# A change to a kernel

A Trainium2 kernel in raw Bass. Each change is traced through the code before it is run; then its result is given, and at the end why.

## The inputs

From the reference program:

~~~python
D_MODEL = 1024
BATCH = 1
SEQ = 256
DEPTH = 2
CHUNK = 64
N_A_LAYERS = max(1, DEPTH // 2)
N_B_LAYERS = DEPTH - N_A_LAYERS
GLA_HEADS = 4
GLA_DK = D_MODEL // 2 // GLA_HEADS
GLA_DV = D_MODEL // GLA_HEADS
GLA_GATE_RANK = 16
GLA_GATE_TAU = 16.0
GLA_HK = GLA_HEADS * GLA_DK
GLA_HV = GLA_HEADS * GLA_DV
GLA_IN = 2 * GLA_HK + 2 * GLA_HV + GLA_GATE_RANK
DIFF_HEADS = 8
DIFF_DH = D_MODEL // (2 * DIFF_HEADS)
DIFF_DV = 2 * DIFF_DH
DIFF_QK = DIFF_HEADS * DIFF_DH
Q_BLOCK = 128
REL_BUCKETS = 32
REL_MAX_DIST = 128
MOE_GROUPS = 4
MOE_EXPERTS_PER_GROUP = 4
MOE_EXPERTS = MOE_GROUPS * MOE_EXPERTS_PER_GROUP
MOE_TOPK = 2
MOE_FF = D_MODEL // 2
DEEPNORM_ALPHA = (2.0 * DEPTH) ** 0.25
DEEPNORM_BETA = (8.0 * DEPTH) ** -0.25
LN_EPS = 1e-5
NEG_INF = -1e30
D_CONV = 256
CONV_GROUPS = 4
CONV_WIDTH = 3
D_GMLP = 256
GMLP_HEADS = 4
GMLP_HEAD_DIM = D_GMLP // GMLP_HEADS
GMLP_CHUNK = 128
HEAD_DIM = 64
NSA_HEADS = 8
NSA_KV_HEADS = 2
NSA_GROUP = NSA_HEADS // NSA_KV_HEADS
def setup_inputs(seed=0):
    out = dict(first_inputs(seed))
    for name, value in second_inputs(seed + 1).items():
        if name != "x":
            out[name + "_2"] = value
    return out
def setup_inputs(seed=0):
    import zlib
    import numpy as np
    out = dict(_drawn_inputs(seed))
    spreads = {}
    factors = {'b_lam_k1': 8.0, 'b_lam_q2': 8.0, 'b_g_sub': 3.939, 'ck_b1_2': 2.935}
    for name, (base, spread) in spreads.items():
        noise = np.random.default_rng([zlib.crc32(name.encode()), seed]).standard_normal(out[name].shape)
        drawn = base * np.exp(spread * noise) if base else spread * noise
        out[name] = jnp.asarray(drawn.astype(out[name].dtype))
    for name, factor in factors.items():
        out[name] = (out[name] * factor).astype(out[name].dtype)
    return out
~~~

## The kernel

This version passes the check below. Parts that the changes do not touch are left out, as marked.

~~~python
import concourse.bass as bass
from concourse import mybir
from contextlib import ExitStack, contextmanager
import math
D = 1024
FF = 2816
CAP = 128
ALPHA = 4.0 ** 0.25
EPS = 1e-5
NEG = -1e30
C_ID, C_J, C_M, C_CAUS, C_VIS, C_TRI, C_OH, C_SEL, C_CADD, C_CMUL, C_I4, C_ONE = (
    0, 128, 256, 384, 512, 640, 768, 1152, 1154, 1186, 1218, 1222)
C_LT = 1224
C_ALL1 = 1352
C_IOTA = 1480
C_OWN = 1608
C_N = 1616
# ... lines 18 to 49 left out
    def then_inc(self, sem, by):
        return self
def nothing(*a, **k):
    return Nothing()
class Lane:
# ... lines 55 to 58 left out
    def wait_ge(self, sem, value):
        if self.e is not None and self.met.get(sem, 0) < value:
            self.met[sem] = value
            self.e.wait_ge(sem, value)
# ... lines 63 to 100 left out
def build(nc, A, cst_d, out):
# ... lines 102 to 112 left out
    def at_(name, shape, dt, off):
        return nc.alloc_sbuf_tensor_at(name, shape, dt, offset=off)
# ... lines 115 to 118 left out
    NR, NS = 7, 4
# ... lines 120 to 124 left out
    BIG = 45056
    big_o = take(BIG)
    sh_o = take(8192)
    gb_o = take(8192)
    B_o = take(8192)
# ... lines 130 to 133 left out
    X = at_("X", [128, 2, 1024], f32, X_o)
    Y = at_("Y", [128, 2, 1024], f32, Y_o)
    XTh = at_("XTh", [128, 8, 256], f32r, XT_o)
    XTl = at_("XTl", [128, 8, 256], f32r, XT_o + 8192)
    hTh = at_("hTh", [128, 22, 256], f32r, big_o)
    hTl = at_("hTl", [128, 22, 256], f32r, big_o + 22528)
    sg = at_("sg", [128, 2, 512], f32, sh_o)
    hd = at_("hd", [128, 2, 512], f32, sh_o + 4096)
    gb = at_("gb", [128, 2, 1024], f32, gb_o)
    cst = at_("cst", [128, C_N], f32, cst_o)
# ... lines 144 to 148 left out
    class Area:
        def __init__(self, suffix=""):
            self.o, self.suffix = big_o, suffix
        def __call__(self, name, shape):
# ... lines 153 to 157 left out
            assert self.o <= big_o + BIG, (name, self.o - big_o)
# ... lines 159 to 173 left out
    comb = small("comb", [128, 2, 16])
# ... lines 175 to 178 left out
    rank = small("rank", [128, 3, 4])
    rest = small("rest", [128, 2, 4])
    gm = small("gm", [128, 2, 4])
    cw_ = small("cwt", [128, 16])
    flag = small("flag", [1, 1], i32)
    fmax = small("fmax", [1, 1])
# ... lines 185 to 193 stand in the diff
        return ctx.enter_context(nc.semaphore(name))
    unit_used = semaphore("unit_used")
    pe_done = semaphore("pe_done")
    act_done = semaphore("act_done")
    dve_done = semaphore("dve_done")
# ... lines 199 to 203 left out
    landed = {n: semaphore(f"landed_{n}") for n in (
        "x0", "x1", "x", "cst", "rel", "lam", "gs", "w2", "bg", "gn", "line", "H", "gb", "rw", "pein", "mx", "out")}
    count, point, final = {}, {}, {}
    def tick(sem, *name, by=1):
        count[sem] = count.get(sem, 0) + by
        if name:
            point[name] = (sem, count[sem])
        return by
    def on(*name):
        return final.get(name, (None, 0)) if not final else final[name]
    def own(sem):
        return (sem, count.get(sem, 0))
    where, tenant, held, turn = {}, {}, set(), [0]
    def bank(pe, *name, hold=False):
        for _ in range(8):
            b = turn[0] % 8
            turn[0] += 1
            if b not in held:
                break
        else:
            raise RuntimeError("no bank")
        if b in tenant:
            pe.wait_ge(*on("free", *tenant[b]))
        tenant[b] = name
        where[name] = b
        if hold:
            held.add(b)
        return b
    def free(sem, *name):
        point[("free", *name)] = own(sem)
# ... lines 234 to 269 left out
        for hf in range(2):
# ... lines 271 to 317 left out
    def round_units(act, upto):
        while rounded[0] < min(upto + 1, NU):
# ... lines 320 to 322 left out
            if i >= NS:
                act.wait_ge(*on("used", i - NS))
            act.activation(Whi[:, i % NS, 0:m * n], raw[:, i % NR, 0:m * n], ACT.Copy).then_inc(
                w_rounded, tick(w_rounded, "rounded", i))
            rounded[0] += 1
    def rest_units(dve, upto):
        while rested[0] < min(upto + 1, NU):
            i = rested[0]
            _, m, n, _, _ = units[i]
            h = Whi[:, i % NS, 0:m * n]
            if i not in pool_units:
                dve.wait_ge(*on("rounded", i))
                dve.tensor_tensor(Wlo[:, i % NR, 0:m * n], raw[:, i % NR, 0:m * n], h.bitcast(f32),
                                  ALU.subtract).then_inc(w_rest, tick(w_rest, "rest", i))
            rested[0] += 1
    def rest_unit_pool(pool, i):
        if i < NU:
            _, m, n, _, _ = units[i]
            pool.wait_ge(*on("rounded", i))
            pool.tensor_tensor(Wlo[:, i % NR, 0:m * n], raw[:, i % NR, 0:m * n],
                               Whi[:, i % NS, 0:m * n].bitcast(f32),
                               ALU.subtract).then_inc(w_rest_pool, tick(w_rest_pool, "rest", i))
# ... lines 345 to 382 left out
    def job_act(act, name, evac, nt=2, skew=False, hold=0, after=False):
# ... lines 384 to 397 left out
    def job_dve(dve, name, evac, nt=2, skew=False, hold=0, after=False):
        gs_ = groups(name, skew, hold)
        for z, group in enumerate(gs_):
            rest_units(dve, group[-1])
            for t in range(nt):
                if t == 0:
                    yield z - 0.5
                if z == len(gs_) - 1 and evac:
                    evac(t, where[(name, t)])
            ahead = not hold or z < len(gs_) - 1
            if ahead and not after:
                rest_units(dve, group[-1] + NS)
            yield z
            if ahead and after:
                rest_units(dve, group[-1] + NS)
# ... lines 413 to 451 left out
    def turn_pe(pe, name, blocks):
# ... lines 453 to 455 left out
        x.then_inc(pe_done, tick(pe_done, *name))
    def turned(name, n):
        return PS[where[name]][:, 0:n * 128].rearrange("p (k n) -> p k n", n=128)
    def split_act(act, name, dst, src):
        act.wait_ge(*on(*name))
        act.activation(dst, src, ACT.Copy).then_inc(act_done, tick(act_done, "hi", *name))
    def split_dve(dve, name, dst, src, high):
        dve.wait_ge(*on("hi", *name))
        dve.tensor_tensor(dst, src, high.bitcast(f32), ALU.subtract).then_inc(
            dve_done, tick(dve_done, "lo", *name))
        free(dve_done, *name)
    def cols(k0, m, t):
        return slice(None), slice(k0, k0 + m), slice(t * 128, t * 128 + 128)
    xs = at_("xs", [128, 2, 8, 128], f32, Y_o)
    def x_in_act(act, t):
        act.wait_ge(*on("landed", f"x{t}"))
        for g in range(2):
            act.activation(XTh[cols(4 * g, 4, t)], xs[:, t, 4 * g:4 * g + 4, :], ACT.Copy).then_inc(
                act_done, tick(act_done, "hi", "xT", 0, t, g))
    def x_in_dve(dve, t):
        for g in range(2):
            c = cols(4 * g, 4, t)
            dve.wait_ge(*on("hi", "xT", 0, t, g))
            dve.tensor_tensor(XTl[c], xs[:, t, 4 * g:4 * g + 4, :], XTh[c].bitcast(f32), ALU.subtract).then_inc(
# ... lines 480 to 488 left out
    def x_turn_dve(dve, v, t):
        for g in range(2):
            n, c = ("xT", v, t, g), cols(4 * g, 4, t)
            split_dve(dve, n, XTl[c], turned(n, 4), XTh[c])
# ... lines 493 to 539 left out
        for hf in range(2):
# ... lines 541 to 550 left out
    def last_unit(v):
        return jobs[BEFORE[v]][-1]
# ... lines 553 to 573 left out
    def second_dve(dve, v):
        x_turn_dve(dve, v, 1)
        rest_units(dve, last_unit(v) + NS)
# ... lines 577 to 591 left out
        for hf in range(2):
# ... lines 593 to 595 left out
    def outer_act(act, v, name, hold=3):
# ... lines 597 to 602 left out
    def outer_dve(dve, v, name, hold=3):
# ... lines 604 to 667 left out
    def ffn_dve(dve, a, l, v, split=True):
# ... lines 669 to 688 left out
        for hf in range(2):
            name = ("fdown", a, l, hf)
            def evac(t, b):
                sum_half_dve(dve, v, t, hf, b, (name, t), product(name, t))
                if (t, hf) != (1, 1):
                    stats_dve(dve, t, hf)
                if hf == 1:
                    sum_done_dve(dve, v, t, split)
# ... lines 697 to 731 left out
    def gla_pe(pe):
# ... lines 733 to 740 left out
        def q_turn():
            pe.wait_ge(*on("landed", "cst"))
            for g in range(2):
# ... lines 744 to 749 left out
                x.then_inc(pe_done, tick(pe_done, "gqT", g))
        def decays():
# ... lines 752 to 757 left out
            x.then_inc(pe_done, tick(pe_done, "dec"))
            for t in range(2):
                b = bank(pe, "after", t)
                pe.matmul(PS[b][:, :], cst[:, C_M:C_M + 128], la[:, t, :], start=True, stop=True).then_inc(
                    pe_done, tick(pe_done, "after", t))
        def update(c):
            t, p0 = c // 2, 64 * (c % 2)
            pr = slice(p0, p0 + 64)
            for g in range(2):
# ... lines 767 to 773 left out
                x.then_inc(pe_done, tick(pe_done, "update", c, g))
        def read(t):
            for g in range(2):
# ... lines 777 to 786 left out
                x.then_inc(pe_done, tick(pe_done, "read", t, g))
        def line():
            b = bank(pe, "line_mm")
            pe.wait_ge(*on("landed", "rel"))
            pe.matmul(PS[b][0:8, 0:384], rel[:, :], cst[0:32, C_OH:C_OH + 384], start=True, stop=True).then_inc(
# ... lines 792 to 795 left out
        def o_ready(pe, k, t):
            if k % 4 == 0:
                pe.wait_ge(*on("lo", "goT", k // 4, t))
# ... lines 799 to 832 left out
    def gla_act(act):
        def evac(name, key, c, func=ACT.Copy, scale=1.0):
            def f(t, b):
                act.wait_ge(*product(name, t))
                act.activation(gP[:, t, c:c + 512], PS[b][:, :], func, scale=scale).then_inc(
                    act_done, tick(act_done, *key, t))
                free(act_done, name, t)
            return f
        def gates():
# ... lines 842 to 847 left out
            for t in range(2):
                act.wait_ge(*own(act_done))
                act.activation(kd[:, t, :], kd[:, t, :], ACT.Ln, bias=cst[:, C_ONE:C_ONE + 1]).then_inc(
                    act_done, tick(act_done, "log1p", t))
        def q_turned():
            for g in range(2):
                act.wait_ge(*on("gqT", g))
                act.activation(gqT[:, 2 * g:2 * g + 2, :],
                               PS[where[("gqT", g)]][:, :].rearrange("p (h n) -> p h n", n=256),
                               ACT.Copy).then_inc(act_done, tick(act_done, "gqTs", g))
# ... lines 858 to 868 left out
        def read(t):
            for g in range(2):
# ... lines 871 to 877 left out
                act.activation(Y[:, t, g * 512:(g + 1) * 512], PS[b][:, :], ACT.Copy).then_inc(
                    act_done, tick(act_done, "go", t, g))
                free(act_done, "read", t, g)
        def line():
            act.wait_ge(*on("line_mm"))
            act.activation(ln[:, :], PS[where[("line_mm",)]][0:8, 0:384], ACT.Copy).then_inc(
# ... lines 884 to 897 left out
        act.activation(lrT[:, :], PS[where[("gla", "lr")]][0:16, 0:256], ACT.Copy).then_inc(
            act_done, tick(act_done, "lrT"))
        free(act_done, "gla", "lr")
        act.wait_ge(*on("landed", "cst"))
        act.activation(idr[:, :], cst[:, C_ID:C_ID + 128], ACT.Copy).then_inc(act_done, tick(act_done))
        act.activation(mkr[:, :], cst[:, C_CAUS:C_CAUS + 128], ACT.Copy).then_inc(act_done, tick(act_done, "mask"))
# ... lines 904 to 927 left out
    def gla_dve(dve):
# ... lines 929 to 935 left out
        def gates():
            for t in range(2):
                dve.wait_ge(*on("log1p", t))
                dve.scalar_tensor_tensor(la[:, t, :], la[:, t, :], 0.0, kd[:, t, :], ALU.min, ALU.subtract).then_inc(
# ... lines 940 to 981 left out
        def out_turn(g, t):
            n, c = ("goT", g, t), cols(4 * g, 4, t)
            split_dve(dve, n, XTl[c], turned(n, 4), XTh[c])
        def run(n):
            return job_dve(dve, ("gla", n), None, after=True)
        x_in_dve(dve, 0)
        rest_units(dve, 3)
        x_in_dve(dve, 1)
        rest_units(dve, 7)
# ... lines 991 to 995 left out
        for z in run("v1"):
            pass
# ... lines 998 to 1030 left out
    def router_act(act, l):
        act.wait_ge(*on("rw", l))
        act.activation(rwh[:, :, :], rw[:, :, :], ACT.Copy).then_inc(act_done, tick(act_done, "router_hi", l))
    def router_dve(dve, l):
# ... lines 1035 to 1040 stand in the diff
        js = jobs[name]
        bs = [bank(pe, name, t, hold=True) for t in range(2)]
        def logits(t):
            for g in range(2):
                pe.wait_ge(*on("lo", "xT", v, t, g))
            first = True
            for k in range(8):
                for a, w in ((XTh, rwh), (XTh, rwl), (XTl, rwh)):
                    x = pe.matmul(PS[b][:, 32 * t:32 * t + 20], a[:, k, t * 128:(t + 1) * 128], w[:, k, :],
                                  start=first, stop=(k == 7 and a is XTl))
                    first = False
            x.then_inc(pe_done, tick(pe_done, "logits_mm", l))
        def gate(u, t):
            use_unit(pe, js[u], t, bs[t], xt_h, xt_l, ready, 0, 7)
        def ranks():
            b = bank(pe, "ranks", l)
            lt, a1 = cst[:, C_LT:C_LT + 128], cst[:, C_ALL1:C_ALL1 + 128]
# ... lines 1058 to 1062 left out
            pe.matmul(PS[b][:, 8:12], a1, oh[:, 1, :], start=False, stop=True).then_inc(
                pe_done, tick(pe_done, "ranks", l))
# ... lines 1065 to 1072 left out
        ranks()
        gate(1, 1)
        held.difference_update(bs)
    def first_gate_pe(pe, P, l):
# ... lines 1077 to 1083 stand in the diff
        act.activation(sg[:, 0, :], PS[where["first", l]][:, :], ACT.Copy).then_inc(
            act_done, tick(act_done, P.name, "sg", 0, 0))
        free(act_done, "first", l)
    def g_(i):
        return gx[:, i, :]
    def gb_(i):
        return bc(gx[:, i, 0:1], (1, 2), (0, 4))
# ... lines 1091 to 1097 stand in the diff
        act.activation(g_(5), g_(5), ACT.Exp).then_inc(act_done, tick(act_done, "top_exp", l))
        round_units(act, js[0] + NS)
        for t in range(2):
            act.wait_ge(*product(name, t))
            act.activation(sg[:, t, :], PS[where[name, t]][:, :], ACT.Silu).then_inc(
                act_done, tick(act_done, "silu", l, t))
            free(act_done, name, t)
    def first_max(dve, dst, src, tmp, mx, *name):
        dve.wait_ge(*own(dve_done))
        dve.tensor_reduce(mx, src, AX.X, ALU.max).then_inc(dve_done, tick(dve_done))
# ... lines 1108 to 1110 left out
        dve.tensor_tensor(tmp, tmp, bc(cst[:, C_I4:C_I4 + 1], (0, 2), (1, 4)), ALU.mult).then_inc(
            dve_done, tick(dve_done))
        dve.wait_ge(*own(dve_done))
        dve.tensor_reduce(gx[:, 7, :], tmp, AX.X, ALU.max).then_inc(dve_done, tick(dve_done))
        dve.wait_ge(*own(dve_done))
# ... lines 1116 to 1122 stand in the diff
        dve.wait_ge(*on("logits_mm", l))
        dve.wait_ge(*on("rw", l))
        dve.tensor_tensor(lg[:, :, :],
                          PS[where[("logits", l)]][:, 0:64].rearrange("p (t n) -> p t n", n=32)[:, :, 0:20],
# ... lines 1127 to 1129 left out
        dve.tensor_tensor(ex, L4, gb_(0), ALU.subtract).then_inc(dve_done, tick(dve_done, "group_gap", l))
# ... lines 1131 to 1136 left out
        dve.tensor_reduce(el, bc(pk_[:, 0, 0:1], (16, 2), (1, 4), (4, 4)), AX.X, ALU.add).then_inc(
# ... lines 1138 to 1140 left out
        dve.tensor_reduce(g_(2), ex, AX.X, ALU.add).then_inc(dve_done, tick(dve_done))
# ... lines 1142 to 1145 left out
        dve.tensor_tensor(g_(5), g_(4), g_(3), ALU.subtract).then_inc(dve_done, tick(dve_done, "top_gap", l))
        dve.wait_ge(*on("ranks", l))
        dve.tensor_copy(rank[:, :, :], PS[where[("ranks", l)]][:, 0:12].rearrange("p (t g) -> p t g", g=4)
                        ).then_inc(dve_done, tick(dve_done))
        free(dve_done, "ranks", l)
        dve.wait_ge(*own(dve_done))
        dve.tensor_scalar(gm[:, :, :], rank[:, 0:2, :], float(CAP), None, ALU.is_lt).then_inc(dve_done, tick(dve_done))
# ... lines 1153 to 1159 stand in the diff
        dve.wait_ge(*on("top_exp", l))
        dve.scalar_tensor_tensor(g_(6), g_(5), 1.0, g_(2), ALU.add, ALU.mult).then_inc(dve_done, tick(dve_done))
        dve.wait_ge(*own(dve_done))
        dve.tensor_scalar(flag[:, :], fmax[:, :], float(CAP), None, ALU.is_gt).then_inc(
# ... lines 1164 to 1173 left out
        dve.tensor_tensor(bc(comb[:, 0, 0:1], (16, 2), (4, 4), (1, 4)), o1b, ohb, ALU.mult).then_inc(
            dve_done, tick(dve_done, "comb", l))
        rest_units(dve, jobs["gate", l, 0, 0][0] + NS)
    class Path:
        def __init__(self, name, pe, act, dve):
            self.name, self.pe, self.act, self.dve = name, pe, act, dve
    def place_dve(dve, P, g, rk, mask):
        for t in range(2):
            dve.tensor_scalar(Pm[:, t, g, :], cst[:, C_IOTA:C_IOTA + 128], rk[:, t, g:g + 1], mask[:, t, g:g + 1],
                              ALU.is_equal, ALU.mult).then_inc(P.dve, tick(P.dve, P.name, "P", g))
    def place_turn_pe(pe, P, l, g):
# ... lines 1185 to 1194 stand in the diff
        act.wait_ge(*on(P.name, "PT", g))
        act.activation(PT[:, g, :], PS[b][:, 0:256], ACT.Copy).then_inc(P.act, tick(P.act, P.name, "PTs", g))
        act.activation(cw_[:, 4 * g:4 * g + 4], PS[b][:, 256:260], ACT.Copy).then_inc(
            P.act, tick(P.act, P.name, "cw", g))
        free(P.act, P.name, "PT", g)
    def gather_pe(pe, P, g):
        pe.wait_ge(*on(P.name, "P", g))
        for kg in range(2):
            b = bank(pe, P.name, "xg", g, kg)
# ... lines 1204 to 1210 stand in the diff
        for kg in range(2):
            n = (P.name, "xg", g, kg)
            act.wait_ge(*on(*n))
            act.activation(XTh[cols(4 * kg, 4, par)], turned(n, 4), ACT.Copy).then_inc(
                P.act, tick(P.act, "hi", *n))
    def gather_dve(dve, P, g, par):
        for kg in range(2):
            n, c = (P.name, "xg", g, kg), cols(4 * kg, 4, par)
            dve.wait_ge(*on("hi", *n))
            dve.tensor_tensor(XTl[c], turned(n, 4), XTh[c].bitcast(f32), ALU.subtract).then_inc(
                P.dve, tick(P.dve, "lo", *n))
            free(P.dve, *n)
    def scatter_pe(pe, P, g, t, hf, yg):
        c = slice(hf * 512, hf * 512 + 512)
# ... lines 1225 to 1231 stand in the diff
        n = (P.name, "scat", g, t, hf)
        dve.wait_ge(*on(*n))
        dve.wait_ge(*on("y0", l))
        dve.tensor_tensor(Y[:, t, c], Y[:, t, c], PS[where[n]][:, :], ALU.add).then_inc(
            P.dve, tick(P.dve, "added", *n))
        free(P.dve, *n)
    def gate_act(act, P, g, j, b, name, done):
# ... lines 1239 to 1241 left out
        act.activation(sg[:, u, :], PS[b][:, :], ACT.Silu).then_inc(P.act, tick(P.act, P.name, "sg", g, j))
        free(P.act, *name)
    def up_dve(dve, P, g, j, b, name, done):
        u = j % 2
        dve.wait_ge(*on(P.name, "sg", g, j))
        dve.wait_ge(*done)
        dve.wait_ge(*on(P.name, "cw", g))
        dve.scalar_tensor_tensor(hd[:, u, :], sg[:, u, :], cw_[:, 4 * g + j:4 * g + j + 1], PS[b][:, :],
                                 ALU.mult, ALU.mult).then_inc(P.dve, tick(P.dve, P.name, "hd", g, j))
        free(P.dve, *name)
    def h_turn_pe(pe, P, g, j):
# ... lines 1253 to 1255 left out
        for q in range(4):
            x = pe.transpose(PS[b][:, q * 128:(q + 1) * 128], hd[:, u, q * 128:(q + 1) * 128],
                             cst[:, C_ID:C_ID + 128])
        x.then_inc(P.pe, tick(P.pe, *n))
    def h_turn_act(act, P, g, j, dst):
        n = (P.name, "hT", g, j)
        act.wait_ge(*on(*n))
        act.activation(dst, turned(n, 4), ACT.Copy).then_inc(P.act, tick(P.act, "hi", *n))
    def h_turn_dve(dve, P, g, j, dst, high):
        n = (P.name, "hT", g, j)
        dve.wait_ge(*on("hi", *n))
        dve.tensor_tensor(dst, turned(n, 4), high.bitcast(f32), ALU.subtract).then_inc(
            P.dve, tick(P.dve, "lo", *n))
        free(P.dve, *n)
    MAIN = [Path(("moe", l), pe_done, act_done, dve_done) for l in range(2)]
    OVER = [Path(("over", l), *(semaphore(f"over{l}_{e}") for e in ("pe", "act", "dve"))) for l in range(2)]
    over_landed = [semaphore(f"over{l}_landed") for l in range(2)]
    def moe_pool(pool, l, v):
        pool.wait_ge(*on("comb", l))
        for t in range(2):
            pool.tensor_scalar(Y[:, t, :], X[:, t, :], ALPHA, None, ALU.mult).then_inc(
                pool_done, tick(pool_done, "y0", l))
        overflow_pool(pool, l, pool.soon())
    def moe_pe(pe, l, v):
# ... lines 1280 to 1302 stand in the diff
                for z in job_pe(pe, ("gate", l, g, j), xh, xl, ready, 1) if g + j else ():
                    if z == 0 and j > 0:
                        h_turn_pe(pe, P, g, j - 1)
# ... lines 1306 to 1326 stand in the diff
        x_turn_pe(pe, v + 1, 0)
    def moe_act(act, l, v):
# ... lines 1329 to 1363 stand in the diff
            bias_table_act(act)
        round_units(act, last_unit(v + 1) + 2)
        x_turn_act(act, v + 1, 0)
    def moe_dve(dve, l, v):
# ... lines 1368 to 1400 stand in the diff
                            stats_dve(dve, t, 0)
        overflow_dve(dve, l, place)
        for t in range(2):
# ... lines 1404 to 1408 left out
        rest_units(dve, last_unit(v + 1) + 2)
        x_turn_dve(dve, v + 1, 0)
        norm_a_dve(dve, v + 1, 1)
        norm_b_dve(dve, v + 1, 1)
    ohTh = at_("ov_hTh", [128, 16, 128], f32r, big_o)
    ohTl = at_("ov_hTl", [128, 16, 128], f32r, big_o + 8192)
    oraw = at_("ov_raw", [128, 2048], f32, big_o + 16384)
    ohi = at_("ov_hi", [128, 2048], f32r, big_o + 24576)
    olo = at_("ov_lo", [128, 2048], f32r, big_o + 32768)
    oY = at_("ov_Y", [128, 1024], f32, big_o + 40960)
    def over_steps(l):
        for g in range(4):
# ... lines 1421 to 1426 left out
            for hf in range(2):
                for k in range(0, 16, 4):
                    yield ("down", g, hf), v[:, k:k + 4, hf * 512:hf * 512 + 512], k, 16
    def over_before(lane, l, v):
        lane.wait_ge(*on("used", last_unit(v + 1)))
        lane.wait_ge(*on(MAIN[l].name, "scat", 3, 1, 1))
        lane.wait_ge(*on("y0", l))
    def over_behind(lane, l):
        P = OVER[l]
        lane.wait_ge(*on(P.name, "yg", 3, 1))
        lane.wait_ge(*on("added", P.name, "scat", 3, 1, 1))
    V_OF = (1, 3)
    def overflow_pool(pool, l, place):
        P = OVER[l]
# ... lines 1441 to 1451 left out
    def overflow_act(act, l, place):
        P = OVER[l]
        act.wait_ge(*on("flag", l))
        met = dict(act.met)
        with act.taken(flag[0:1, 0:1], f"over{l}_act", place):
            over_before(act, l, V_OF[l])
            for i, (name, v, k, nk) in enumerate(over_steps(l)):
# ... lines 1459 to 1465 left out
                act.activation(ohi[:, :], oraw[:, :], ACT.Copy).then_inc(P.act, tick(P.act, P.name, "ohi", i))
# ... lines 1467 to 1471 left out
                if k + 4 == nk and name[0] == "down":
                    act.wait_ge(*on(P.name, "omm", i))
                    act.wait_ge(*on(P.name, "scat", g - 1, 1, 1) if g else (None, 0))
                    act.activation(oY[:, name[2] * 512:name[2] * 512 + 512],
                                   PS[where[(P.name, "out", *name)]][:, :], ACT.Copy).then_inc(
# ... lines 1477 to 1480 left out
    def overflow_dve(dve, l, place):
        P = OVER[l]
        dve.wait_ge(*on("flag", l))
        met = dict(dve.met)
        with dve.taken(flag[0:1, 0:1], f"over{l}_dve", place):
            over_before(dve, l, V_OF[l])
            for i, (name, v, k, nk) in enumerate(over_steps(l)):
# ... lines 1488 to 1494 left out
                dve.tensor_tensor(olo[:, :], oraw[:, :], ohi[:, :].bitcast(f32), ALU.subtract).then_inc(
# ... lines 1496 to 1510 left out
    def overflow_pe(pe, l, place):
        P = OVER[l]
        pe.wait_ge(*on("flag", l))
        met, kept, t0 = dict(pe.met), dict(tenant), turn[0]
        with pe.taken(flag[0:1, 0:1], f"over{l}_pe", place):
            over_before(pe, l, V_OF[l])
            held.update(where[MAIN[l].name, "scat", 3, t, 1] for t in range(2))
            for i, (name, v, k, nk) in enumerate(over_steps(l)):
                g = name[1]
                if k == 0 and name == ("gate", g, 0):
                    gather_pe(pe, P, g)
                    place_turn_pe(pe, P, l, g)
                    for kg in range(2):
                        pe.wait_ge(*on("lo", P.name, "xg", g, kg))
# ... lines 1525 to 1537 left out
                if k + 4 == nk:
                    held.discard(b)
                    if name[0] == "up":
                        h_turn_pe(pe, P, g, name[2])
                        pe.wait_ge(*on("lo", P.name, "hT", g, name[2]))
# ... lines 1543 to 1564 left out
    def bias_table_pool(pool):
        pool.wait_ge(*on("landed", "line"))
        pool.wait_ge(*on(MAIN[0].name, "hT", 3, 3))
        fetch(pool, "H", dH[:, :, :], bass.AP(hs_d, 0, [[1, 128], [384, 8], [1, 256]]))
    def bias_table_pe(pe):
        for g in range(4):
            b = bank(pe, "bias", g)
            pe.wait_ge(*on("landed", "H"))
            pe.matmul(PS[b][:, :], cst[:, C_J:C_J + 128], dH[:, 2 * g:2 * g + 2, :].rearrange("p h n -> p (h n)"),
                      start=True, stop=True).then_inc(pe_done, tick(pe_done, "bias", g))
    def bias_table_act(act):
        for g in range(4):
            act.wait_ge(*on("bias", g))
            act.activation(dB[:, 2 * g:2 * g + 2, :], PS[where["bias", g]][:, :].rearrange("p (h n) -> p h n", n=256),
                           ACT.Copy).then_inc(act_done, tick(act_done, "bias_copy"))
            free(act_done, "bias", g)
    def diff_pool(pool):
        for j in range(2):
            sv = dss[:, :, 4 * j:4 * j + 4]
            pool.wait_ge(*on("dss", j))
            pool.tensor_tensor(sv, sv, bc(cst[:, C_ONE + 1:C_ONE + 2], (0, 2), (0, 4)), ALU.pow).then_inc(
                pool_done, tick(pool_done, "drr", j))
        norm_pool(pool, 3)
    def diff_pe(pe):
        ready = x_ready(2)
        def trs():
# ... lines 1591 to 1596 left out
            x.then_inc(pe_done, tick(pe_done, "dT", 0, 0))
        def scores(h):
            pe.wait_ge(*on("dTs", 3, h // 4))
            pe.wait_ge(*on("kz"))
            for t in range(2):
# ... lines 1602 to 1606 left out
                x.then_inc(pe_done, tick(pe_done, "score", h, t))
        def flip(h):
# ... lines 1609 to 1614 left out
            x.then_inc(pe_done, tick(pe_done, "flip", h))
        def values(h):
# ... lines 1617 to 1623 left out
            x.then_inc(pe_done, tick(pe_done, "value", h))
# ... lines 1625 to 1628 left out
        def o_ready(pe, k, t):
            if k % 4 == 0:
                pe.wait_ge(*on("lo", "doT", k // 4, t))
# ... lines 1632 to 1668 left out
    def diff_act(act):
        def evac(key, c, scale=1.0):
            name = ("df", *key)
            def f(t, b):
                n = units[jobs[name][0]][2]
                act.wait_ge(*product(name, t))
                act.activation(dP[:, t, c:c + n], PS[b][:, 0:n], ACT.Copy, scale=scale).then_inc(
                    act_done, tick(act_done, "dP", *key, t))
                free(act_done, name, t)
            return f
        def part(m, j):
# ... lines 1680 to 1684 left out
            if m < 2:
                act.activation(dT[:, 4 * m + 2 * j:4 * m + 2 * j + 2, :], src, ACT.Copy, scale=0.125).then_inc(
                    act_done, tick(act_done, "dTs", m, j))
            else:
                for odd in range(2):
                    ps = slice(64 * odd, 64 * odd + 64)
# ... lines 1691 to 1770 left out
    def diff_dve(dve):
        def zeros():
            for odd in range(2):
                ps = slice(64 * (1 - odd), 64 * (1 - odd) + 64)
# ... lines 1775 to 1952 left out
        P, qT, kz = M.P, M.qT, M.kz
# ... lines 1954 to 2132 left out
    def mixer_act(act, l, v):
        M = MX[l]
        P, qT, kz = M.P, M.qT, M.kz
        def evac(n, c, func=ACT.Copy):
            name = ("mx", l, n)
            w = min(units[jobs[name][0]][2], 2560 - c)
            def f(t, b):
                act.wait_ge(*product(name, t))
                act.activation(P[:, t, c:c + w], PS[b][:, 0:w], func).then_inc(act_done, tick(act_done, "mP", l, n, t))
                if n == "kw":
                    act.activation(M.gl[:, t, :], PS[b][:, 256:280], ACT.Sigmoid).then_inc(
                        act_done, tick(act_done, "gl", l, t))
                free(act_done, name, t)
            return f
# ... lines 2147 to 2173 left out
        def keys_cmp():
            act.wait_ge(*on("kc", l))
            for g in range(2):
                ps = slice(64 * g, 64 * g + 64)
# ... lines 2178 to 2180 left out
        def k_turn():
            act.wait_ge(*on("kT", l))
            for g in range(2):
                ps = slice(64 * g, 64 * g + 64)
# ... lines 2185 to 2221 left out
        def values(i):
            g, t = ITEMS[i]
            act.wait_ge(*on("mo", l, i))
            ps = slice(64 * g, 64 * g + 64)
# ... lines 2226 to 2281 left out
    def mixer_dve(dve, l, v):
        M = MX[l]
        P = M.P
# ... lines 2285 to 2297 left out
        def windows():
            dve.wait_ge(*on("pein", l))
            for i in range(2):
                for g in range(2):
                    b = where[("window", l, i, g)]
                    dve.wait_ge(*on("window", l, i, g))
                    for l2 in range(2):
                        ps = slice(64 * l2, 64 * l2 + 64)
# ... lines 2306 to 2625 left out
~~~

## The check

Each version is built for the chip and then run in the instruction-level simulator with its race detector on. The run must end, and the outputs must be finite and agree with the reference within bounds. A version can fail by a data race, a semaphore race, a deadlock, NaN or inf, wrong values, a read of memory that it has not written, or a refusal by the build. The simulator fills memory that was never written with NaN and refuses most reads of bytes that still belong to an earlier tile. The race detector takes semaphore waits and drains, with what follows from them, as order. Queue order serves between TensorE's matmuls and transposes, except in the row-tile case below; on another engine it does not order a compute instruction's write after an earlier compute instruction's read, whatever the distance. It also counts as data races, when nothing orders them, two engines on one PSUM bank and 32-partition quadrant, reads included; two matmuls from different row tiles of one tiling mode into one bank and quadrant; and two Pool instructions in which different Q7 cores both read or both write the same 16 partitions, the cores being counted from each operand's start partition. A wait on an engine's compute instruction covers its earlier compute instructions. Most reads of SBUF or PSUM bytes last written under another tensor's name are refused, padding included.

## Change 1, to the kernel above

~~~diff
--- before.py
+++ after.py
@@ -185,9 +185,8 @@
     cw = small("cw", [128, 2, 3])
     gbs = small("gbs", [128, 4])
     b1 = small("b1", [128, 2])
-    Pm = at_("Pm", [128, 2, 4, 128], f32, B_o)
-    PT = at_("PT", [128, 4, 256], f32, B_o + 4096)
-    Yg = [at_(f"Yg{i}", [128, 1024], f32, big_o + 22528 * i + 16384) for i in range(2)]
+    Pm = at_("Pm", [128, 2, 4, 128], f32r, B_o)
+    PT = at_("PT", [128, 4, 256], f32r, B_o + 4096)
     hs_d = nc.dram_tensor("line_scratch", [8, 384], f32, kind="Internal")
     PS = [ctx.enter_context(nc.psum_tensor(f"ps{i}", [128, 512], f32)) for i in range(8)]
     def semaphore(name):
@@ -1035,6 +1034,49 @@
         dve.wait_ge(*on("router_hi", l))
         dve.tensor_tensor(rwl[:, :, :], rw[:, :, :], rwh[:, :, :].bitcast(f32), ALU.subtract).then_inc(
             dve_done, tick(dve_done, "router", l))
+    Xnh = at_("Xnh", [128, 2, 1024], f32r, big_o)
+    Xnl = at_("Xnl", [128, 2, 1024], f32r, big_o + 8192)
+    mTh = at_("mo_hTh", [128, 16, 128], f32r, big_o)
+    mTl = at_("mo_hTl", [128, 16, 128], f32r, big_o + 8192)
+    XGh = (XTh, at_("XGh", [128, 8, 256], f32r, big_o + 16384))
+    XGl = (XTl, at_("XGl", [128, 8, 256], f32r, big_o + 24576))
+    Ygh = at_("Ygh", [128, 1024], f32r, big_o + 32768)
+    Ygl = at_("Ygl", [128, 1024], f32r, big_o + 36864)
+    def x_split_act(act, l, v, t):
+        act.wait_ge(*on("x", v, t))
+        act.activation(Xnh[:, t, :], X[:, t, :], ACT.Copy).then_inc(act_done, tick(act_done, "xn_hi", l, t))
+    def x_split_dve(dve, l, t):
+        dve.wait_ge(*on("xn_hi", l, t))
+        dve.tensor_tensor(Xnl[:, t, :], X[:, t, :], Xnh[:, t, :].bitcast(f32), ALU.subtract).then_inc(
+            dve_done, tick(dve_done, "xn", l))
+    def gather_two_pe(pe, l, p):
+        P = MAIN[l]
+        pe.wait_ge(*on(P.name, "P", 2 * p + 1))
+        pe.wait_ge(*on("xn", l))
+        for kg in range(4):
+            b = bank(pe, P.name, "xg", p, kg)
+            for q in range(2):
+                k = 2 * kg + q
+                for t in range(2):
+                    for a in (Xnh, Xnl):
+                        x = pe.matmul(PS[b][:, q * 256:(q + 1) * 256], a[:, t, k * 128:(k + 1) * 128],
+                                      Pm[:, t, 2 * p:2 * p + 2, :], start=t == 0 and a is Xnh, stop=t == 1 and a is Xnl)
+            x.then_inc(pe_done, tick(pe_done, P.name, "xg", p, kg))
+    def gathered(l, p, kg):
+        return PS[where[MAIN[l].name, "xg", p, kg]][:, :].rearrange("p (k n) -> p k n", n=256)
+    def gather_two_act(act, l, p):
+        for kg in range(4):
+            n = (MAIN[l].name, "xg", p, kg)
+            act.wait_ge(*on(*n))
+            act.activation(XGh[p][:, 2 * kg:2 * kg + 2, :], gathered(l, p, kg), ACT.Copy).then_inc(
+                act_done, tick(act_done, "hi", *n))
+    def gather_two_dve(dve, l, p):
+        for kg in range(4):
+            n, k = (MAIN[l].name, "xg", p, kg), slice(2 * kg, 2 * kg + 2)
+            dve.wait_ge(*on("hi", *n))
+            dve.tensor_tensor(XGl[p][:, k, :], gathered(l, p, kg), XGh[p][:, k, :].bitcast(f32),
+                              ALU.subtract).then_inc(dve_done, tick(dve_done, "lo", *n))
+            free(dve_done, *n)
     def route_pe(pe, l, v):
         b = bank(pe, "logits", l, hold=True)
         name, ready = ("gate", l, 0, 0), x_ready(v)
@@ -1077,7 +1119,7 @@
         b = bank(pe, "first", l)
         for t in range(2):
             pe.wait_ge(*on("silu", l, t))
-            x = pe.matmul(PS[b][:, :], Pm[:, t, 0, :], sg[:, t, :], start=t == 0, stop=t == 1)
+            x = pe.matmul(PS[b][:, :], Pm[:, t, 0, :].bitcast(f32), sg[:, t, :], start=t == 0, stop=t == 1)
         x.then_inc(pe_done, tick(pe_done, "first", l))
     def first_gate_act(act, P, l):
         act.wait_ge(*on("first", l))
@@ -1091,7 +1133,9 @@
     def route_act(act, l, v):
         ex, name = o4[:, 1, :, :], ("gate", l, 0, 0)
         js = jobs[name]
+        x_split_act(act, l, v, 0)
         second_act(act, v)
+        x_split_act(act, l, v, 1)
         act.wait_ge(*on("group_gap", l))
         act.activation(ex, ex, ACT.Exp).then_inc(act_done, tick(act_done, "group_exp", l))
         act.wait_ge(*on("top_gap", l))
@@ -1116,7 +1160,10 @@
         dve.tensor_tensor(dst, tmp, bc(gx[:, 7, 0:1], (1, 2), (0, 4)), ALU.is_equal).then_inc(
             dve_done, tick(dve_done, *name))
     def route_dve(dve, l, v):
-        second_dve(dve, v)
+        x_turn_dve(dve, v, 1)
+        for t in range(2):
+            x_split_dve(dve, l, t)
+        rest_units(dve, last_unit(v) + NS - 1)
         tmp, ex, el, o1, o2 = (o4[:, i, :, :] for i in range(5))
         L4 = lg[:, :, 0:4]
         OH = oh[:, :, :]
@@ -1153,7 +1200,8 @@
         dve.wait_ge(*own(dve_done))
         dve.tensor_tensor(gm[:, :, :], gm[:, :, :], oh[:, :, :], ALU.mult).then_inc(dve_done, tick(dve_done))
         dve.wait_ge(*own(dve_done))
-        place_dve(dve, MAIN[l], 0, rank, gm)
+        for g in range(2):
+            place_dve(dve, MAIN[l], g, rank, gm)
         dve.tensor_scalar(rest[:, :, :], rank[:, 0:2, :], float(CAP), None, ALU.subtract).then_inc(
             dve_done, tick(dve_done))
         dve.tensor_reduce(fmax[:, :], rank[0:1, 2, :], AX.X, ALU.max).then_inc(dve_done, tick(dve_done))
@@ -1185,10 +1233,10 @@
         b = bank(pe, P.name, "PT", g)
         pe.wait_ge(*on(P.name, "P", g))
         for t in range(2):
-            pe.transpose(PS[b][:, t * 128:(t + 1) * 128], Pm[:, t, g, :], cst[:, C_ID:C_ID + 128])
+            pe.transpose(PS[b][:, t * 128:(t + 1) * 128], Pm[:, t, g, :].bitcast(f32), cst[:, C_ID:C_ID + 128])
         pe.wait_ge(*on("comb", l))
         for t in range(2):
-            x = pe.matmul(PS[b][:, 256:260], Pm[:, t, g, :], comb[:, t, 4 * g:4 * g + 4], start=t == 0, stop=t == 1)
+            x = pe.matmul(PS[b][:, 256:260], Pm[:, t, g, :].bitcast(f32), comb[:, t, 4 * g:4 * g + 4], start=t == 0, stop=t == 1)
         x.then_inc(P.pe, tick(P.pe, P.name, "PT", g))
     def place_turn_act(act, P, g):
         b = where[(P.name, "PT", g)]
@@ -1204,7 +1252,7 @@
             for q in range(4):
                 k = 4 * kg + q
                 for t in range(2):
-                    x = pe.matmul(PS[b][:, q * 128:(q + 1) * 128], X[:, t, k * 128:(k + 1) * 128], Pm[:, t, g, :],
+                    x = pe.matmul(PS[b][:, q * 128:(q + 1) * 128], X[:, t, k * 128:(k + 1) * 128], Pm[:, t, g, :].bitcast(f32),
                                   start=t == 0, stop=t == 1)
             x.then_inc(P.pe, tick(P.pe, P.name, "xg", g, kg))
     def gather_act(act, P, g, par):
@@ -1225,7 +1273,15 @@
         b = bank(pe, P.name, "scat", g, t, hf)
         pe.wait_ge(*on(P.name, "PTs", g))
         pe.wait_ge(*on(P.name, "yg", g, hf))
-        pe.matmul(PS[b][:, :], PT[:, g, t * 128:(t + 1) * 128], yg[:, c], start=True, stop=True).then_inc(
+        pe.matmul(PS[b][:, :], PT[:, g, t * 128:(t + 1) * 128].bitcast(f32), yg[:, c], start=True, stop=True).then_inc(
+            P.pe, tick(P.pe, P.name, "scat", g, t, hf))
+    def scatter_halves_pe(pe, P, g, t, hf):
+        c = slice(hf * 512, hf * 512 + 512)
+        b = bank(pe, P.name, "scat", g, t, hf)
+        pe.wait_ge(*on(P.name, "PTs", g))
+        pe.wait_ge(*on(P.name, "yg", g, hf))
+        pe.matmul(PS[b][:, :], PT[:, g, t * 128:(t + 1) * 128], Ygh[:, c], start=True, stop=False)
+        pe.matmul(PS[b][:, :], PT[:, g, t * 128:(t + 1) * 128], Ygl[:, c], start=False, stop=True).then_inc(
             P.pe, tick(P.pe, P.name, "scat", g, t, hf))
     def scatter_dve(dve, P, l, g, t, hf):
         c = slice(hf * 512, hf * 512 + 512)
@@ -1280,23 +1336,23 @@
         P = MAIN[l]
         place = pe.soon()
         route_pe(pe, l, v)
-        gather_pe(pe, P, 0)
+        gather_two_pe(pe, l, 0)
         first_gate_pe(pe, P, l)
         place_turn_pe(pe, P, l, 0)
         for g in range(4):
             par = g % 2
             ps = slice(par * 128, par * 128 + 128)
             def xh(k, t):
-                return XTh[:, k, ps]
+                return XGh[g // 2][:, k, ps]
             def xl(k, t):
-                return XTl[:, k, ps]
+                return XGl[g // 2][:, k, ps]
             def hh(k, t):
-                return hTh[:, k, ps]
+                return mTh[:, k, :]
             def hl(k, t):
-                return hTl[:, k, ps]
+                return mTl[:, k, :]
             def ready(pe, k, t):
-                if k % 4 == 0:
-                    pe.wait_ge(*on("lo", P.name, "xg", g, k // 4))
+                if k % 2 == 0:
+                    pe.wait_ge(*on("lo", P.name, "xg", g // 2, k // 2))
             def h_ready(pe, k, t):
                 pe.wait_ge(*on("lo", P.name, "hT", g, k // 4))
             for j in range(4):
@@ -1306,21 +1362,21 @@
                     elif z == 0 and g > 0:
                         for t in range(2):
                             for hf in range(2):
-                                scatter_pe(pe, P, g - 1, t, hf, Yg[1 - par])
+                                scatter_halves_pe(pe, P, g - 1, t, hf)
                 for z in job_pe(pe, ("up", l, g, j), xh, xl, ready, 1):
-                    pass
+                    if z + g + j == 0:
+                        gather_two_pe(pe, l, 1)
             for hf in range(2):
                 for z in job_pe(pe, ("down", l, g, hf), hh, hl, h_ready, 1, hold=int((g, hf) == (3, 1))):
                     if z == 0 and hf == 0:
                         h_turn_pe(pe, P, g, 3)
                     if z == 0 and hf == 1 and g < 3:
-                        gather_pe(pe, P, g + 1)
                         place_turn_pe(pe, P, l, g + 1)
                     if z == 0 and hf == 1 and g == 3:
                         for t in range(2):
-                            scatter_pe(pe, P, 3, t, 0, Yg[1])
+                            scatter_halves_pe(pe, P, 3, t, 0)
         for t in range(2):
-            scatter_pe(pe, P, 3, t, 1, Yg[1])
+            scatter_halves_pe(pe, P, 3, t, 1)
         overflow_pe(pe, l, place)
         if l == 0:
             bias_table_pe(pe)
@@ -1329,35 +1385,33 @@
         P = MAIN[l]
         place = act.soon()
         route_act(act, l, v)
-        gather_act(act, P, 0, 0)
+        gather_two_act(act, l, 0)
         first_gate_act(act, P, l)
         place_turn_act(act, P, 0)
         round_units(act, jobs["gate", l, 0, 0][1] + NS)
         for g in range(4):
-            par = g % 2
             for j in range(4):
                 name = ("gate", l, g, j)
                 def gate(t, b):
                     gate_act(act, P, g, j, b, (name, t), product(name, t))
                 for z in job_act(act, name, gate, 1) if g + j else ():
                     if z == 0 and j > 0:
-                        h_turn_act(act, P, g, j - 1, hTh[cols(4 * (j - 1), 4, par)])
+                        h_turn_act(act, P, g, j - 1, mTh[:, 4 * j - 4:4 * j, :])
                 for z in job_act(act, ("up", l, g, j), None, 1):
-                    pass
+                    if z + g + j == 0:
+                        gather_two_act(act, l, 1)
             for hf in range(2):
                 name = ("down", l, g, hf)
                 def evac(t, b):
                     act.wait_ge(*product(name, t))
-                    if g > 1:
-                        act.wait_ge(*on(P.name, "scat", g - 2, 1, 1))
-                    act.activation(Yg[par][:, hf * 512:hf * 512 + 512], PS[b][:, :], ACT.Copy).then_inc(
-                        act_done, tick(act_done, P.name, "yg", g, hf))
-                    free(act_done, name, t)
+                    if g > 0:
+                        act.wait_ge(*on(P.name, "scat", g - 1, 1, 1))
+                    act.activation(Ygh[:, hf * 512:hf * 512 + 512], PS[b][:, :], ACT.Copy).then_inc(
+                        act_done, tick(act_done, P.name, "yg_hi", g, hf))
                 for z in job_act(act, name, evac, 1, hold=int((g, hf) == (3, 1))):
                     if z == 0 and hf == 0:
-                        h_turn_act(act, P, g, 3, hTh[cols(12, 4, par)])
+                        h_turn_act(act, P, g, 3, mTh[:, 12:16, :])
                     if z == 0 and hf == 1 and g < 3:
-                        gather_act(act, P, g + 1, 1 - par)
                         place_turn_act(act, P, g + 1)
         overflow_act(act, l, place)
         if l == 0:
@@ -1368,33 +1422,37 @@
         P = MAIN[l]
         place = dve.soon()
         route_dve(dve, l, v)
-        gather_dve(dve, P, 0, 0)
+        gather_two_dve(dve, l, 0)
         rest_units(dve, jobs["gate", l, 0, 0][1] + NS)
-        for g in range(1, 4):
+        for g in range(2, 4):
             place_dve(dve, P, g, rank, gm)
         for g in range(4):
-            par = g % 2
             for j in range(4):
                 name = ("up", l, g, j)
                 def up(t, b):
                     up_dve(dve, P, g, j, b, (name, t), product(name, t))
                 for z in job_dve(dve, ("gate", l, g, j), None, 1) if g + j else ():
                     if z == 0 and j > 0:
-                        c = cols(4 * (j - 1), 4, par)
-                        h_turn_dve(dve, P, g, j - 1, hTl[c], hTh[c])
+                        c = slice(4 * j - 4, 4 * j)
+                        h_turn_dve(dve, P, g, j - 1, mTl[:, c, :], mTh[:, c, :])
                     elif z == 0 and g > 0:
                         for t in range(2):
                             for hf in range(2):
                                 scatter_dve(dve, P, l, g - 1, t, hf)
                 for z in job_dve(dve, name, up, 1):
-                    pass
+                    if z + g + j == 0:
+                        gather_two_dve(dve, l, 1)
             for hf in range(2):
-                for z in job_dve(dve, ("down", l, g, hf), None, 1, hold=int((g, hf) == (3, 1))):
+                name = ("down", l, g, hf)
+                def evac(t, b):
+                    c = slice(hf * 512, hf * 512 + 512)
+                    dve.wait_ge(*on(P.name, "yg_hi", g, hf))
+                    dve.tensor_tensor(Ygl[:, c], PS[b][:, :], Ygh[:, c].bitcast(f32), ALU.subtract).then_inc(
+                        dve_done, tick(dve_done, P.name, "yg", g, hf))
+                    free(dve_done, name, t)
+                for z in job_dve(dve, name, evac, 1, hold=int((g, hf) == (3, 1))):
                     if z == 0 and hf == 0:
-                        c = cols(12, 4, par)
-                        h_turn_dve(dve, P, g, 3, hTl[c], hTh[c])
-                    if z == 0 and hf == 1 and g < 3:
-                        gather_dve(dve, P, g + 1, 1 - par)
+                        h_turn_dve(dve, P, g, 3, mTl[:, 12:16, :], mTh[:, 12:16, :])
                     if z == 0 and hf == 1 and g == 3:
                         for t in range(2):
                             scatter_dve(dve, P, l, 3, t, 0)
~~~

### Trace

1. Hunks in order.
- Allocation: `Pm`, `PT` become f32r; `Yg` is removed.
- New tensors in the big area: `Xnh`, `Xnl`, `mTh`, `mTl`, `XGh[1]`, `XGl[1]`, `Ygh`, `Ygl`; new `x_split_*` and `gather_two_*`.
- `first_gate_pe`, `place_turn_pe`, `gather_pe`, `scatter_pe`: `.bitcast(f32)` on `Pm`/`PT`.
- `route_act`: two `x_split_act`. `route_dve`: two `x_split_dve`, lookahead `NS - 1`, `Pm` groups 0 and 1 placed early.
- `scatter_halves_pe`: two matmuls per bank.
- `moe_pe`/`moe_act`/`moe_dve`: paired gathers, one `mTh`/`mTl`, evacuation split into `yg_hi` (ScalarE) and `yg` (VectorE).

2. Space, bytes per partition from `big_o`: `Xnh` 0–8192, `Xnl` 8192–16384, `mTh` 0–8192 (16×128×4), `mTl` 8192–16384, `XGh[1]` 16384–24576, `XGl[1]` 24576–32768, `Ygh` 32768–36864, `Ygl` 36864–40960. The top, 40960, is under `BIG = 45056`. `mTh`/`mTl` alias `Xnh`/`Xnl`.

3. Are the first writes of `Xnh`/`Xnl` ordered after the FFN's reads of `hTh` (0–22528)? `x_split_act` waits `on("x", v, t)`. That X follows the sum halves, which wait `product(name, t)` of `fdown`. For t=0, `Xnh[:, 0, :]` covers bytes 0–4096, which is `hTh` k=0..3 for both token tiles (1024 bytes per k). Those k chunks for tile 1 are read in the early groups of `("fdown", hf=1)`, and the tile-0 product comes in the last group, so PE order covers them. `x_split_dve` runs after `x_turn_dve(dve, v, 1)` on the VectorE queue, which waits on the hi copy of tile 1's transposes and so follows all of `fdown`. The skew and hold grouping lines are left out; the printed waits show no gap.

4. `"xn"` is ticked for t=0 and t=1, and the point keeps the later count. `gather_two_pe` waits `on("xn", l)`, which covers both `Xnl` halves and, through `xn_hi`, both `Xnh` halves. Its wait `on(P.name, "P", 2p+1)` covers group 2p, placed earlier on the same engine.

5. Gather matmuls: kg=0, q=0 writes columns 0:256 with k=0; q=1 writes 256:512 with k=1; kg=3, q=1 gives k=7, columns 896:1024 of `Xnh`. The moving operand `Pm[:, t, 2p:2p+2, :]` is 256 wide. The Trainium skill, "PSUM — Partial Sum Buffer", states that a first matmul clears the bank's written bits but not its data. Group q=0 has finished its four matmuls before q=1 starts, so its sums stay.

6. `gather_two_act(l, 0)` overwrites `XTh` k pairs in both tiles. TensorE's readers are the logits and `gate(u, t)` in `route_pe`, all issued before `gather_two_pe`. The wait `on(*n)` on a later matmul covers them. `gather_two_dve` waits `"hi"`, so ScalarE and VectorE take each bank in turn. `ready` at k=0,2,4,6 waits `lo` of kg 0..3; g=2 and g=3 read `XGh[1]` columns 0:128 and 128:256, matching groups 2 and 3.

7. Does `mTh` overwrite `Xnh` before gather p=1 reads it? Gather 1 is issued at z=0 of `("up", l, 0, 0)`. The first `mTh` write waits `on(hT, 0, 0)`, ticked by `h_turn_pe` inside `("gate", l, 0, 1)`, later on PE. That wait closes it. For g=1, `h_turn(1, 0)` is issued after both `down` jobs of g=0, so their reads of `mTh`/`mTl` are covered the same way.

8. Deadlock at gather 1? It takes four banks while the `up` bank is held. Each `bank` waits for the free point of the previous tenant: `ranks` and three of the p=0 gather banks. All of these are freed by ScalarE or VectorE before their own `up` job. `P` 2 and 3 are placed before the VectorE loop. ScalarE's `gather_two_act(l, 1)` sits after its z=0 yield; `job_act`'s lookahead is left out. In `job_dve`, `rest_units(dve, group[-1] + NS)` precedes `yield z`, needing units rounded that wait only on the use of group 0's units, which PE issues before its gather.

9. `route_dve` lookahead: `rest_units(dve, last_unit(v) + NS - 1)` rests one unit fewer than before. With L = `last_unit(v)`, units through L+3 are rested, and the next rest comes at the end of `route_dve`. The route gate uses `js[0]` and `js[1]`, which lie just after L if the gate job follows; L+1 and L+2 are within reach. Rounding unit L+3 needs `used` L−1, which came before the norm.

10. `Ygh`/`Ygl` reuse. ScalarE's evacuation for g>0 waits `on(P.name, "scat", g - 1, 1, 1)`, the last scatter of g−1, issued in `("gate", l, g, 0)`. VectorE's `Ygl` write waits `yg_hi`, which inherits that order. At g=3, `Ygh[:, 512:1024]` is written while the scatters (3, t, 0) read columns 0:512, a disjoint range. The scatter waits `yg`, now ticked after `Ygl` and therefore after `Ygh`. The down bank is read by ScalarE, then by VectorE after `yg_hi`, and freed by `free(dve_done, name, t)`.

11. Late-bound closure: in `moe_dve`, `up` uses `name`, set at the top of each j trip; the `down` loop rebinds it only after the j loop ends. `evac` runs within its own hf trip, so each sees the right name.

12. Cycle at the down evacuation? In the last group, `job_dve` calls `rest_units(group[-1])`, then `evac`, then the lookahead. ScalarE's `yg_hi` needs only the product and the earlier scatter. The scatters of g−1 take banks freed by earlier ScalarE or VectorE work, and `scatter_dve` follows in the same order. With hold at (3,1), the scatters (3, t, 0) need `yg(3, 0)`, produced in the previous job, so the chain ends there.

13. Other tenants of the big area. `bias_table_pool` fetches `dH` after `pool.wait_ge(*on(MAIN[0].name, "hT", 3, 3))`. That point is PE's transpose at z=0 of `("down", 0, 3, 0)`. After it, the old code still used `hTh` k 0–15 (0–16384), `hTl` k 0–15 (22528–38912) and `Yg[1]` (38912–43008), and was finished with `Yg[0]` (16384–20480). `dH` is 8×256×4 = 8192 bytes. No free 8192-byte run exists in the old big area (16384–22528 is 6144), so `dH` lies outside it. A wait on that transpose fits the `sg`/`hd` region of 8192 bytes, whose last reader on the main path it is, and which this change leaves alone. The allocation itself is left out.

14. Overflow path: `over_before` waits the last scatter and `y0`, and the `ov_*` tensors are written under their own names before being read. `gather_pe` there reads `Pm` bitcast to f32 against f32 `X`.

15. Operand legality. VectorE writes f32r `Pm` by `tensor_scalar`; 0/1 values are exact. ScalarE writes f32r `PT`. Each matmul pairs f32r with f32r or f32 with f32. On an f32 bitcast read of bytes written as f32r, and on a 3-D f32r moving operand, the Trainium skill does not say. High plus low halves against one-hot matrices keep the precision.

16. Weighing. No printed line gives a certain fault. The riskiest new access is the `mTh` write over `Xnh`, closed by `act.wait_ge(*on(*n))` in `h_turn_act`, whose transpose follows gather 1 on PE. Next is the early `Xnh` write over `hTh`, resting on `act.wait_ge(*on("x", v, t))`. The remaining risk sits in the grouping lines that are left out. The forecast is a pass.

Verdict before the run: it passes the check (chance of passing: 66 in 100).

### Result

The version passed the check.

## Why change 1 passed

A near version read memory that it had not written, or went out of bounds:

~~~text
RuntimeError: Attempt to read data for sbuf tensor Pm_90 (id: 48) accessed memory that's potentially conflicting with
  - Pmr_92 (line 114, 
~~~

From that version to this one (the hunks that bear on the fault; 4 others are left out):

~~~diff
--- before.py
+++ after.py
@@ -186,8 +186,6 @@
     gbs = small("gbs", [128, 4])
     b1 = small("b1", [128, 2])
-    Pm = at_("Pm", [128, 2, 4, 128], f32, B_o)
-    PT = at_("PT", [128, 4, 256], f32, B_o + 4096)
-    Pmr = at_("Pmr", [128, 2, 4, 128], f32r, B_o)
-    PTr = at_("PTr", [128, 4, 256], f32r, B_o + 4096)
+    Pm = at_("Pm", [128, 2, 4, 128], f32r, B_o)
+    PT = at_("PT", [128, 4, 256], f32r, B_o + 4096)
     hs_d = nc.dram_tensor("line_scratch", [8, 384], f32, kind="Internal")
     PS = [ctx.enter_context(nc.psum_tensor(f"ps{i}", [128, 512], f32)) for i in range(8)]
@@ -1122,5 +1120,5 @@
         for t in range(2):
             pe.wait_ge(*on("silu", l, t))
-            x = pe.matmul(PS[b][:, :], Pm[:, t, 0, :], sg[:, t, :], start=t == 0, stop=t == 1)
+            x = pe.matmul(PS[b][:, :], Pm[:, t, 0, :].bitcast(f32), sg[:, t, :], start=t == 0, stop=t == 1)
         x.then_inc(pe_done, tick(pe_done, "first", l))
     def first_gate_act(act, P, l):
@@ -1230,5 +1228,5 @@
     def place_dve(dve, P, g, rk, mask):
         for t in range(2):
-            dve.tensor_scalar(Pmr[:, t, g, :], cst[:, C_IOTA:C_IOTA + 128], rk[:, t, g:g + 1], mask[:, t, g:g + 1],
+            dve.tensor_scalar(Pm[:, t, g, :], cst[:, C_IOTA:C_IOTA + 128], rk[:, t, g:g + 1], mask[:, t, g:g + 1],
                               ALU.is_equal, ALU.mult).then_inc(P.dve, tick(P.dve, P.name, "P", g))
     def place_turn_pe(pe, P, l, g):
@@ -1236,13 +1234,13 @@
         pe.wait_ge(*on(P.name, "P", g))
         for t in range(2):
-            pe.transpose(PS[b][:, t * 128:(t + 1) * 128], Pm[:, t, g, :], cst[:, C_ID:C_ID + 128])
+            pe.transpose(PS[b][:, t * 128:(t + 1) * 128], Pm[:, t, g, :].bitcast(f32), cst[:, C_ID:C_ID + 128])
         pe.wait_ge(*on("comb", l))
         for t in range(2):
-            x = pe.matmul(PS[b][:, 256:260], Pm[:, t, g, :], comb[:, t, 4 * g:4 * g + 4], start=t == 0, stop=t == 1)
+            x = pe.matmul(PS[b][:, 256:260], Pm[:, t, g, :].bitcast(f32), comb[:, t, 4 * g:4 * g + 4], start=t == 0, stop=t == 1)
         x.then_inc(P.pe, tick(P.pe, P.name, "PT", g))
     def place_turn_act(act, P, g):
         b = where[(P.name, "PT", g)]
         act.wait_ge(*on(P.name, "PT", g))
-        act.activation(PTr[:, g, :], PS[b][:, 0:256], ACT.Copy).then_inc(P.act, tick(P.act, P.name, "PTs", g))
+        act.activation(PT[:, g, :], PS[b][:, 0:256], ACT.Copy).then_inc(P.act, tick(P.act, P.name, "PTs", g))
         act.activation(cw_[:, 4 * g:4 * g + 4], PS[b][:, 256:260], ACT.Copy).then_inc(
             P.act, tick(P.act, P.name, "cw", g))
~~~

The easiest place to break was the shared bytes at `B_o`. The new paired gather takes the placement matrix as f32r, while `first_gate_pe` and `place_turn_pe` pair it with the f32 operands `sg`, `cst` and `comb`.

The near version met both needs with two tensors at one offset, `Pm` (f32) and `Pmr` (f32r). `place_dve` wrote `Pmr[:, t, g, :]`, and TensorE then read `Pm[:, t, 0, :]`. The message names exactly this pair, `Pm_90` against `Pmr_92`. It does not name the instruction. The likely one is the matmul in `first_gate_pe`, which `moe_pe` issues before `place_turn_pe`.

The deciding rule comes from the check and its message, not from a skill page: most reads of bytes last written under another tensor's name are refused. This version keeps one tensor, `Pm = at_("Pm", [128, 2, 4, 128], f32r, B_o)`, writes it as `Pm[:, t, g, :]` and reads it as `Pm[:, t, 0, :].bitcast(f32)`, so writer and reader share a name. The earlier kernel also had only `Pm`.

The other aliases obey the same rule. `Xnh`/`Xnl` (0–16384) are written under their names before `on("xn", l)`. `mTh`/`mTl` overwrite them only after `act.wait_ge(*on(*n))` in `h_turn_act`, whose transposes follow the second gather on TensorE.

On a chip both names address the same bytes, so the refusal likely belongs to the checker alone; not run.

The trace in hindsight. Step 3 is false in naming the FFN as the earlier user of the big area. The MoE runs at v = 1 and v = 3 (`V_OF = (1, 3)`), after GLA, which takes in X at v = 0, and after the differential attention, which starts from `x_ready(2)`. So the X that `x_split_act` waits for follows those layers and not `fdown`. Step 16 repeats the error when it speaks of the `Xnh` write over `hTh`. What those bytes held before is allocated in left-out lines, and only the result shows the write ordered. Steps 7 and 10 hold: they close the `mTh` write over `Xnh` and the reuse of `Ygh`/`Ygl`.

The trace never stated that `Pm` is written and read under one name, which is what the near run turns on. Step 15 left the bitcast read and the 3-D f32r moving operand open; the result settles both for the build and the simulator only.

Steps 8 and 12 rested on left-out grouping and job lines. Step 9 guessed that the gate job's units follow `last_unit(v)`. Step 13 inferred where `dH` lies without its allocation. Step 14 rested on partly left-out overflow lines, and no message shows that path was taken.

To carry over. When one SBUF buffer must serve as both f32r and f32, check that every read names the tensor that last wrote those bytes. A `.bitcast` view of one tensor passed this check, while a second tensor at the same offset was refused.
